# A change to a kernel

A Trainium2 kernel in raw Bass. Each change is traced through the code before it is run; then its result is given, and at the end why.

## The inputs

From the reference program:

~~~python
D_MODEL = 2048
BATCH = 1
SEQ = 256
DEPTH = 2
DEC_BATCH = 8
DEC_SEQ = 1
PAST_LEN = 2048
PAGE_SIZE = 128
MIX_WIDTH = D_MODEL
N_MEM = 256
MEM_HEADS = 4
MEM_HEAD_DIM = 128
MEM_WIDTH = MEM_HEADS * MEM_HEAD_DIM
TOK_WIDTH = MIX_WIDTH - MEM_WIDTH
FOX_HEAD_DIM = 128
FOX_HEADS = TOK_WIDTH // FOX_HEAD_DIM
RWKV_HEAD_DIM = 64
RWKV_HEADS = TOK_WIDTH // RWKV_HEAD_DIM
DECAY_LORA = 96
ICLR_LORA = 96
SHIFT_DIM = 3 * TOK_WIDTH + DECAY_LORA + ICLR_LORA
FOX_IN = 3 * TOK_WIDTH + FOX_HEADS + MEM_WIDTH + MIX_WIDTH
RWKV_IN = SHIFT_DIM + MEM_WIDTH + MIX_WIDTH
FOX_SPLITS = (TOK_WIDTH, 2 * TOK_WIDTH, 3 * TOK_WIDTH, 3 * TOK_WIDTH + FOX_HEADS, 3 * TOK_WIDTH + FOX_HEADS + MEM_WIDTH)
RWKV_SPLITS = (SHIFT_DIM, SHIFT_DIM + MEM_WIDTH)
SHIFT_SPLITS = (TOK_WIDTH, 2 * TOK_WIDTH, 3 * TOK_WIDTH, 3 * TOK_WIDTH + DECAY_LORA)
N_FOX_LAYERS = (DEPTH + 1) // 2
N_RWKV_LAYERS = DEPTH // 2
Q_BLOCK = 128
RMS_EPS = 1e-6
GN_EPS = 64e-5
NEG_INF = -1e30
~~~

The reference program's inputs, by name, type and shape:

~~~text
x_prompt: float32 [1, 256, 2048]
x_sample: float32 [8, 1, 2048]
cache_fox_k: float32 [1, 160, 128, 12, 128]
cache_fox_v: float32 [1, 160, 128, 12, 128]
cache_fox_logf: float32 [1, 160, 128, 12]
cache_mem_k: float32 [2, 8, 256, 4, 128]
cache_mem_v: float32 [2, 8, 256, 4, 128]
state_rwkv_wkv: float32 [1, 8, 24, 64, 64]
state_rwkv_shift: float32 [1, 8, 1, 4800]
page_table: int32 [8, 16]
mem_prompt: float32 [1, 256, 2048]
g_pre: float32 [2, 2048]
g_post: float32 [2, 2048]
g_mem: float32 [2, 2048]
w_mem: float32 [2, 2048, 1024]
w_o: float32 [2, 2048, 2048]
fox_w_in: float32 [1, 2048, 7180]
fox_b_f: float32 [1, 12]
rwkv_w_in: float32 [1, 2048, 7360]
rwkv_mu: float32 [1, 4800]
rwkv_w0: float32 [1, 1536]
rwkv_w_w2: float32 [1, 96, 1536]
rwkv_a0: float32 [1, 1536]
rwkv_w_a2: float32 [1, 96, 1536]
rwkv_k_k: float32 [1, 1536]
rwkv_k_a: float32 [1, 1536]
rwkv_r_k: float32 [1, 1536]
rwkv_ln_w: float32 [1, 1536]
rwkv_ln_b: float32 [1, 1536]
~~~

## The kernel

This version passes the check below. Parts that the changes do not touch are left out, as marked.

~~~python
from contextlib import ExitStack
import numpy as np
import concourse.bass as bass
from concourse import mybir
F32 = mybir.dt.float32
I32 = mybir.dt.int32
ALU = mybir.AluOpType
ACT = mybir.ActivationFunctionType
AX = mybir.AxisListType
P = 128
D = 2048
KT = D // P
NPR = 256
NS = 8
T = NPR + NS
# ... lines 16 to 24 left out
U = 256
# ... lines 26 to 33 left out
AR = 11930
# ... lines 35 to 70 left out
UNITS = [("wq", n, "q", 2 * n) for n in range(6)] + [("wqm0", n, "qm", 2 * n) for n in range(2)]
# ... lines 72 to 76 left out
    for name, unit, kind in (("wkv", 2 * n, "k"), ("wkv", 2 * n + 1, "v")):
# ... lines 78 to 99 left out
M_WO0 = 2 * len(UNITS)
UNITS += [("wo0", n, "wo", 2 * n) for n in range(8)]
M_OF = {(u[2], u[3] + t): 2 * n + t for n, u in enumerate(UNITS) for t in range(2)}
M_LORA, M_QM1, M_RKV, M_G1, M_WO1 = 88, 90, 94, 130, 146
# ... lines 104 to 109 stand in the diff
NPG = [NS if x == MS else PAGES for x in STREAMS]
KST = [sum(NPG[:n]) for n in range(N_STREAMS + 1)]
NK = KST[-1]
V_OVER = NK - KRING
K_FILLS, V_FILLS = NK // KRING, NK // VRING
# ... lines 115 to 125 left out
CST = [sum(NCH[:n]) for n in range(N_STREAMS + 1)]
# ... lines 127 to 157 left out
        for part in [(*x, n) for n in range(4)] if x[0] == "unit" else [x]:
# ... lines 159 to 162 left out
def trunk_step(nc, I, O):
    ctx = ExitStack()
    with ctx:
        def sb(name, shape, dt=F32):
            return ctx.enter_context(nc.sbuf_tensor(name, shape, dt))
        sems = {}
        def sem(name):
            if name not in sems:
                sems[name] = ctx.enter_context(nc.semaphore(name))
            return sems[name]
        xT = sb("xT", [P, KT, T])
        qT = xT
        hT = sb("hT", [P, KT, T])
        oT = sb("oT", [P, KT, T])
        gT = sb("gT", [P, KT, T])
        wring = sb("wring", [P, 2, KT * U])
# ... lines 179 to 189 left out
        arena = sb("arena", [P, AR])
# ... lines 191 to 203 left out
        psum = ctx.enter_context(nc.psum_tensor("psum", [P, 8, 512], F32))
# ... lines 205 to 226 left out
        S = r0.take(2, PAGES * FH)
# ... lines 228 to 263 left out
        sq0 = re.take(2, T)
        acc0, accg, accx, accxx, prx, inv2 = (re.take(T) for _ in range(6))
# ... lines 266 to 304 left out
        sq1, acc1 = sx[:, 0:2, :], sx[:, 2, :]
# ... lines 306 to 322 left out
        rw1 = Region(wring[:, :, :].rearrange("p a n -> p (a n)"), 2 * KT * U)
# ... lines 324 to 327 left out
        kpg = wring[:, :, :].rearrange("p a n -> p (a n)").rearrange("p (r n) -> p r n", r=NS)
        rl = Region(arena[:, late_at:late_at + 2048], 2048)
        qb1 = rl.take(3, MH * P)
        ov1 = rl.take(4 * P)
        rl2 = Region(arena[:, late2_at:late2_at + 2 * T], 2 * T)
        SM1 = rl2.take(2, 32)
        PM1 = rl2.take(96)
        mx1, dg1, ps1 = (rl2.take(32) for _ in range(3))
# ... lines 336 to 341 stand in the diff
        gpre = lambda l: gvec[:, 0, l, :]
        gpost = lambda l: gvec[:, 1, l, :]
        gmem = lambda l: gvec[:, 2, l, :]
        memv = gflat[:, 0:KT * NMEM].rearrange("p (k t) -> p k t", k=KT)
        memv0 = oT[:, :, 0:NMEM]
# ... lines 347 to 351 left out
            def do(self, ins):
                self.n += 1
                ins.then_inc(self.s, 1)
                self.eng.wait_ge(self.s, val(self.i, self.per, self.n))
# ... lines 356 to 361 left out
        near = nc.dram_tensor("near", (4, 8, BLK * BLK), F32, kind="Internal").ap()
        solvedU = nc.dram_tensor("solved_u", (4, 8, BLK * BLK), F32, kind="Internal").ap()
        solvedT = nc.dram_tensor("solved_t", (4, 8, BLK * BLK), F32, kind="Internal").ap()
        vcols = nc.dram_tensor("vcols", (2, NS, 64), F32, kind="Internal").ap()
        block = ctx.enter_context(nc.Block())
        @block.sync
        def _(sp):
            sp.dma_start(gvec[:, :, :, :].rearrange("p a l k -> p (a l k)"), I["gvec"]).then_inc(sem("vec_in"), 16)
            for c in range(4):
                sp.dma_start(xT[:, 4 * c:4 * c + 4, :], I["xT"][:, 4 * c:4 * c + 4, :]).then_inc(sem(f"x_quarter{c}"), 16)
                part = slice(4 * c * U, (4 * c + 4) * U)
                sp.dma_start(wring[:, 0, part], I["wq"][0][:, part]).then_inc(sem(f"w_quarter{c}"), 16)
            sp.dma_start(cst[:, :], I["consts"]).then_inc(sem("const_in"), 16)
            def unit(arr, index, slot, full="w_full"):
                dst = wring[:, slot, :]
                if isinstance(index, int):
                    src = arr[index]
                else:
# ... lines 380 to 385 stand in the diff
                    unit(I[name], index, u % 2, "w0_full")
                if u == 1:
                    sp.dma_start(gflat[:, 0:KT * NMEM], I["memT"].rearrange("p k t -> p (k t)")).then_inc(sem("mem_in"), 16)
                    sp.dma_start(bf[:, :], I["bf"]).then_inc(sem("vec_in2"), 16)
                    sp.dma_start(muL[:, :], I["muL"]).then_inc(sem("vec_in2"), 16)
                    sp.dma_start(lnv[:, :, :].rearrange("p a b -> p (a b)"), I["lnv"]).then_inc(sem("vec_in2"), 16)
                    sp.dma_start(shL[:, :, :], I["shL"]).then_inc(sem("vec_in2"), 16)
                if (kind, first) == ("wo", 2):
                    sp.wait_ge(sem("u_out"), 1)
# ... lines 395 to 397 left out
                    sp.dma_start(xT[:, :, :], I["xT"]).then_inc(sem("x_in2"), 16)
            sp.wait_ge(sem("p_done"), M_LORA - 2)
            for n in range(2):
                sp.dma_start(wring[:, 0, n * KT * LORA:(n + 1) * KT * LORA], I["wl"][n]).then_inc(sem("w_full0"), 16)
            sp.wait_ge(sem("p_done"), M_LORA)
            unit(I["wqm1"], 0, 1)
            def pair(index, name, dst, full):
# ... lines 405 to 409 left out
            sp.wait_ge(sem("p_done"), M_LORA + 2)
# ... lines 411 to 414 left out
            sp.wait_ge(sem("p_done"), M_QM1 + 4)
            sp.dma_start(masks, I["masks"]).then_inc(sem("masks_in"), 16)
# ... lines 417 to 429 left out
            def late_unit(v):
                sp.wait_ge(sem("p_done"), M_G1 - 3 if v == 0 else M_G1 if v < 3 else M_G1 + 2 * (v - 3) + 2)
                sp.dma_start(gunit[:, v % 3, :], I["wg1"][v] if v < 8 else I["wo1"][v - 8]).then_inc(sem(f"u_full{v % 3}"), 16)
# ... lines 433 to 444 left out
                    sp.wait_ge(sem("p_done"), M_RKV + 3 * (o + 2))
# ... lines 446 to 474 left out
            pool.wait_ge(sem("p_done"), 2)
# ... lines 476 to 492 left out
                    pool.wait_ge(sem("v_used"), n - VRING + 1)
# ... lines 494 to 502 left out
        def _(pe):
            mm = nc.tensor.matmul
            def tile(m, rhs, n):
# ... lines 506 to 510 left out
                if bank < 2:
                    pe.wait_ge(sem("p_free"), m + 1)
                for k in range(KT):
                    last = mm(psum[:, bank, 0:n], w[:, k, t * P:(t + 1) * P], rhs[:, k, 0:n], start=(k == 0), stop=(k == KT - 1))
                last.then_inc(sem("p_done"), 1)
            def half_tile(m, half, rhs, n):
                u, t, slot = m // 2, m % 2, m // 2 % 2
                if half == 0:
                    if t == 0:
                        pe.wait_ge(sem(f"w0_full{slot}"), 16 * (u // 2 + u % 2))
                    pe.wait_ge(sem("p_free"), m + 1)
# ... lines 522 to 524 left out
                if half:
                    last.then_inc(sem("p_done"), 1)
            def first_tiles():
                for c in range(4):
                    pe.wait_ge(sem(f"w_quarter{c}"), 16)
                    pe.wait_ge(sem("h_out"), c + 1)
                    for t in range(2):
# ... lines 532 to 534 left out
                        if c == 3:
                            last.then_inc(sem("p_done"), 1)
            def lora_tiles(after):
                pe.wait_ge(sem("w_full0"), 32)
                for t in range(2):
                    pe.wait_ge(sem("p_free"), M_LORA + t + 1)
                for k in range(KT):
                    if k % 4 == 0:
                        pe.wait_ge(sem("h_out"), after + k // 4 + 1)
                    for t in range(2):
                        m = M_LORA + t
                        w = wring[:, 0, t * KT * LORA:(t + 1) * KT * LORA].rearrange("p (k n) -> p k n", k=KT)
                        last = mm(psum[0:LORA, m % 2, 0:T], w[:, k, :], hT[:, k, :], start=(k == 0), stop=(k == KT - 1))
                        if k == KT - 1:
                            last.then_inc(sem("p_done"), 1)
            def memory_queries():
                for t in range(4):
# ... lines 552 to 554 left out
                    w = wring[:, slot, :].rearrange("p (k n) -> p k n", k=KT)
                    pe.wait_ge(sem("p_free"), m + 1)
                    for k in range(KT):
                        last = mm(psum[:, m % 2, 0:T], w[:, k, t % 2 * P:(t % 2 + 1) * P], hT[:, k, :], start=(k == 0), stop=(k == KT - 1))
                    last.then_inc(sem("p_done"), 1)
            def late_half(m, half):
                v, t = (m - M_G1) // 2, m % 2
                if half == 0:
                    if t == 0:
                        pe.wait_ge(sem(f"u_full{v % 3}"), 16 * (v // 3 + 1))
# ... lines 565 to 576 stand in the diff
                        pe.wait_ge(sem("n_sq"), k // 4 + 1)
                    last = mm(A[:, 0:n], ones, buf[:, k, 0:n], start=(k == 0), stop=(k == KT - 1))
                last.then_inc(sem("n_ss"), 1)
            def scores(o, keys, queries, causal):
# ... lines 581 to 623 left out
            def memory_rows(layer, h):
                pe.wait_ge(sem("p_free"), M_OF[f"m{layer}", MH + h] + 1 + 2)
                pe.wait_ge(sem(B_FREE["mr", layer, h][0]), B_FREE["mr", layer, h][1])
# ... lines 627 to 629 left out
            def value_rows(n):
                pe.wait_ge(sem("p_free"), M_OF["v", 2 * n + 1] + 1 + 2)
# ... lines 632 to 643 left out
            def step(name, *at):
                if name == "unit":
                    _, _, kind, first = UNITS[at[0]]
# ... lines 647 to 665 left out
                            pe.wait_ge(sem("p_free"), M_OF["m0", 3] + 1 + 2)
# ... lines 667 to 669 left out
                        pe.wait_ge(sem("p_free"), M_OF["k", h // 2 * 2 + 1] + 1 + 2)
                        scores(at[0], kvp[:, h % 2, 0:NPR], qT[:, h, 0:NPR], True)
                elif name == "T":
                    pe.wait_ge(sem(B_FREE["T", at[0]][0]), B_FREE["T", at[0]][1])
# ... lines 674 to 683 left out
            def spread_queries(n, c):
                x, nth = STREAMS[n], CST[n] + c
                pe.wait_ge(sem("qb_c"), nth)
                if nth < 2:
                    pe.wait_ge(sem("p_free"), M_OF["q", 4 * c + 3] + 1 + 2)
# ... lines 689 to 691 left out
                    pe.wait_ge(sem("p_free"), M_OF["qm", 3] + 1 + 2)
# ... lines 693 to 735 left out
                last.then_inc(sem("v_used"), 1)
# ... lines 737 to 742 left out
            def late_step(name, n):
                if name == "q":
                    nth = CST[-1] + n
# ... lines 746 to 761 left out
                elif name == "values":
# ... lines 763 to 772 left out
                    last.then_inc(sem("v_used"), 1)
# ... lines 774 to 778 left out
            for u in range(6):
                if u == 0:
# ... lines 781 to 783 left out
                    mm(A[:, 0:T], ones, oT[:, 4, 0:T], start=True, stop=True).then_inc(sem("n_ss"), 1)
# ... lines 785 to 805 left out
            pe.wait_ge(sem("p_free"), M_OF["q", 11] + 1 + 2)
            spread_queries(0, 2)
            for slot in range(SLOTS):
                done = V_ENDS.get(slot)
                if done is not None:
                    turn_outputs(*done)
                steps = SLOT_STEPS[slot]
                if done is not None and steps and steps[0][0] == "unit":
# ... lines 814 to 824 left out
                        denominators(n)
                for x in steps:
                    step(*x)
                for x in SPREAD_AT.get(slot, ()):
# ... lines 829 to 836 stand in the diff
            lora_tiles(8)
            memory_queries()
            def turn_of(o):
                fill, prepare, solve, late = (0 <= n < RP for n in (o + 2, o + 1, o, o - 1))
                b, a = o % 2, (o + 1) % 2
                w = runit[:, b, :].rearrange("p (k n) -> p k n", k=KT)
                def project_part(n):
                    if (o, n) in EARLY_AT:
                        late_half(M_G1 + EARLY_AT[o, n] // 2, EARLY_AT[o, n] % 2)
# ... lines 846 to 850 left out
                    if n % 4 == 0:
                        pe.wait_ge(sem("p_free"), m + 1)
# ... lines 853 to 857 left out
                    if n % 4 == 3:
                        last.then_inc(sem("p_done"), 1)
# ... lines 860 to 915 left out
                def level_d(n):
# ... lines 917 to 925 left out
                    for q in range(4):
                        x, at0, W = X[:, q // 2, :], (q % 2) * 256, Wsb[:, q * P:(q + 1) * P]
                        if n == 0:
                            U = TU16[:, q, P:2 * P]
# ... lines 930 to 986 left out
                if not prepare and fill:
                    heads = {0: "S0", 2: "T0 S1", 3: "O0", 4: "T1 S2", 5: "O1", 6: "T2 S3", 7: "O2", 8: "T3", 9: "O3"}
                    for n in range(12):
                        project_part(n)
                        for x in heads.get(n, "").split():
                            h = int(x[1])
                            nth = MH + FH + h
                            if x == "S0":
                                pe.wait_ge(sem("p_free"), M_QM1 + 4 + 2)
# ... lines 996 to 1041 left out
            pe.wait_ge(sem("lr_out"), 1)
            for o in range(-2, RP + 1):
                turn_of(o)
            for n in range(EARLY, 32):
# ... lines 1046 to 1053 stand in the diff
        def _(act):
            ac = nc.scalar.activation
            act.dma_start(wfb, I["wf"]).then_inc(sem("wf_in"), 16)
            act.sem_inc(sem("p_free"), 2)
            def tile_out(i, per, m, dst, n, func=ACT.Copy, scale=1.0, width=P, then=None):
                act.wait_ge(sem("p_done"), val(i, per, m + 1))
                ac(dst, psum[0:width, m % 2, 0:n], func, scale=scale).then_inc(sem("p_free"), 1)
            def dyn(buf, i, k):
                return buf[:, bass.ds(i + k, 1), :].rearrange("p a t -> p (a t)")
# ... lines 1063 to 1075 stand in the diff
                    act.wait_ge(sem("stored_mem"), 32)
                    act.wait_ge(sem("mr_t"), MH)
                act.wait_ge(sem("p_done"), m + 1)
                ac(kmT[:, n, :] if n < MH else mvT[:, n - MH, :], psum[:, m % 2, 0:NMEM], ACT.Copy).then_inc(sem("p_free"), 1)
                if n == 2 * MH - 1:
                    act.wait_ge(sem("p_free"), m + 1 + 2)
                    act.dma_start(O["mk"][layer], kmT[:, :, :].rearrange("p h t -> p (h t)")).then_inc(sem("stored_mem"), 16)
                    act.dma_start(O["mv"][layer], mvT.rearrange("p h t -> p (h t)")).then_inc(sem("stored_mem"), 16)
            def kv_tile(kind, m, n):
                j = n % 2
                if kind == "k" and j == 0:
# ... lines 1087 to 1089 left out
                b = 2 * (kind == "v") + j
                act.wait_ge(sem("p_done"), m + 1)
                ac(kvp[:, b, :], psum[:, m % 2, 0:T], ACT.Copy)
                ac((kS, vS)[kind == "v"][:, n, :], psum[:, m % 2, NPR:T], ACT.Copy).then_inc(sem("p_free"), 1)
                if j == 1:
                    act.wait_ge(sem("p_free"), m + 1 + 2)
# ... lines 1096 to 1104 left out
            def turned(o, causal, PTw):
                act.wait_ge(sem("at_t"), o + 1)
                act.wait_ge(sem("at_y"), o)
                if causal:
                    ac(PTw[:, 0, :], B[:, 0:NPR], ACT.Copy)
                    ac(PTw[:, 1, P:NPR], B[:, NPR + P:2 * NPR], ACT.Copy).then_inc(sem("at_pt"), 1)
                else:
                    ac(PTw[:, :, :].rearrange("p a t -> p (a t)"), B[:, :], ACT.Copy).then_inc(sem("at_pt"), 1)
            def weighed(o, dst):
                act.wait_ge(sem("at_y"), o + 1)
                ac(dst, Y[:, 0:NPR], ACT.Copy).then_inc(sem("at_o"), 1)
            def step(name, *at):
                if name == "unit":
                    _, _, kind, first = UNITS[at[0]]
                    for t in (at[1] // 2,) if at[1] % 2 else ():
# ... lines 1120 to 1124 left out
                        elif kind == "g":
                            if n == 0:
                                act.wait_ge(sem("p_done"), M_MEM1 + 1)
# ... lines 1128 to 1130 left out
                elif name == "f" and at[0] == 0:
                    act.wait_ge(sem("f_vec"), 1)
                    ac(ftmp, ftmp, ACT.Exp, scale=-1.0).then_inc(sem("f_act"), 1)
# ... lines 1134 to 1143 left out
                elif name == "mr":
                    layer, h = at
# ... lines 1146 to 1159 left out
            def queries_out(n, c):
                x, nth = STREAMS[n], CST[n] + c
# ... lines 1162 to 1172 left out
                    act.wait_ge(sem("v_used"), KST[n - 1])
# ... lines 1174 to 1180 left out
                act.wait_ge(sem("v_used"), KST[n] + (4 * part + 4 if mem else PAGES))
# ... lines 1182 to 1192 left out
            def late_step(name, n):
                if name == "q":
                    act.wait_ge(sem("qb_t"), CST[-1] + n + 1)
                    if n >= 3:
                        act.wait_ge(sem("k_used"), NK + n - 2)
                    ac(qb1[:, n % 3, :], Wp, ACT.Copy).then_inc(sem("qb_c"), 1)
# ... lines 1199 to 1201 left out
                elif name == "values":
                    act.wait_ge(sem("v_used"), NK + n + 1)
                    if n:
                        act.wait_ge(sem("ov_t"), OV_TURNS + n)
                    ac(ov1, Vp, ACT.Copy).then_inc(sem("ov_c"), 1)
                elif name == "out":
                    act.wait_ge(sem("ov_t"), OV_TURNS + n + 1)
                    src = Vp.rearrange("p (m c) -> p m c", m=4)[:, :, 0:100:33]
                    ac(o11[:, 4 * n:4 * n + 4, :], src, ACT.Copy).then_inc(sem("ov_c"), 1)
# ... lines 1211 to 1217 left out
            for u in range(6):
# ... lines 1219 to 1226 left out
                if u == 4:
                    queries_out(0, 1)
                    for nth, c in enumerate((1, 2, 0)):
                        act.wait_ge(sem("d_t"), nth + 1)
                        ac(DS.rearrange("p (n h) -> p h n", h=FH)[:, 4 * c:4 * c + 4, :],
                           (Wp, Xp, Vp)[c].rearrange("p (h n) -> p h n", h=4), ACT.Copy).then_inc(sem("lf_d"), 1)
            queries_out(0, 2)
            nth = 0
            for slot in range(SLOTS + 1):
                if slot in V_ENDS:
                    outputs_turned(*V_ENDS[slot], nth)
                    nth += 1
# ... lines 1239 to 1248 left out
                    queries_out(*x)
                if slot == MERGE_AT:
                    act.wait_ge(sem("mg_in"), 1)
                    ac(e1, e1, ACT.Exp)
# ... lines 1253 to 1259 stand in the diff
                act.wait_ge(sem("x_new"), c + 1)
                for k in range(4 * c, 4 * c + 4):
                    last = ac(hT[:, k, :], xT[:, k, :], ACT.Copy, scale=gpre(1)[:, k:k + 1])
                last.then_inc(sem("h_out"), 1)
# ... lines 1264 to 1269 left out
            ac(wlT[0:LORA, 1, :], sx[0:LORA, 1, :], ACT.Copy).then_inc(sem("lr_out"), 1)
            def turn_of(o):
# ... lines 1272 to 1279 left out
                def projected(t):
# ... lines 1281 to 1292 left out
                    act.wait_ge(sem("p_done"), m + 1)
                    ac(pb[:, t, 1:T + 1], psum[:, m % 2, 0:T], ACT.Copy)
                    ac(shout[:, 3 * (o + 2) + t, :], psum[:, m % 2, NPR - 1:T], ACT.Copy)
                    ac(pm[:, t, :], psum[:, m % 2, 0:T], ACT.Copy, scale=om[:, b, t:t + 1]).then_inc(sem("p_free"), 1)
                def level(n):
                    if solve:
                        act.wait_ge(sem("lv_w"), 3 * o + n + 1)
                        if n < 2:
                            ac(Wsb, Wp, ACT.Copy).then_inc(sem("ws_out"), 1)
                        else:
                            ac(Wsb[64:P, 0:256], Wp[64:P, 0:256], ACT.Copy).then_inc(sem("ws_out"), 1)
# ... lines 1304 to 1308 left out
                def right_side(c):
                    if solve:
                        act.wait_ge(sem("c_y"), 2 * o + c + 1)
                        ac(CT, (Y, Wp)[c][:, 0:P], ACT.Copy, scale=-1.0).then_inc(sem("ct_out"), 1)
                def right_turned(c):
                    if solve:
                        act.wait_ge(sem("c_t"), 2 * o + c + 1)
                        ac(Cn, Vp[:, c * 256:c * 256 + P], ACT.Copy).then_inc(sem("c_out"), 1)
# ... lines 1317 to 1324 left out
                if not prepare and fill:
                    own_share()
                    for x in "E0 T0 E1 p0 W0 T1 E2 W1 T2 E3 p1 W2 T3 W3 p2".split():
                        n = int(x[1])
                        nth = MH + FH + n
# ... lines 1330 to 1349 left out
                if prepare:
# ... lines 1351 to 1355 left out
                    ac(lw[:, NPR:T], lw[:, NPR:T], ACT.Exp, scale=-EXPM).then_inc(sem("ex_out"), 1)
# ... lines 1357 to 1371 left out
                if prepare:
                    act.wait_ge(sem("nm_zero"), 1)
                    act.wait_ge(sem("gm_out"), 4 * (o + 2))
                    for n in range(2):
# ... lines 1376 to 1378 left out
                        for s in range(0, P, 2 * m):
                            last = ac(NM[s:s + m, n, :, s + m:s + 2 * m], GM[s:s + m, a, :, s + m:s + 2 * m], ACT.Copy)
# ... lines 1381 to 1392 left out
            for n in range(EARLY, 32):
                if n % 2:
                    tile_out(None, 1, M_G1 + n // 2, gT[:, n // 2, :], T, func=ACT.Silu)
                if n in LATE:
# ... lines 1397 to 1403 stand in the diff
                act.dma_start(O["yT"][:, 4 * c * T:(4 * c + 4) * T], xT[:, 4 * c:4 * c + 4, :].rearrange("p k t -> p (k t)"))\
                    .then_inc(sem("stored_y"), 16)
            act.wait_ge(sem("stored_y"), 64)
            act.wait_ge(sem("stored_lf"), 16)
# ... lines 1408 to 1412 left out
        def _(dve):
            v_ = nc.vector
            tt, ts, stt = v_.tensor_tensor, v_.tensor_scalar, v_.scalar_tensor_tensor
# ... lines 1416 to 1420 left out
            def inverse_root(o, n, buf):
                dve.wait_ge(sem("n_ss"), o + 1)
                ts(buf[:, 0:n], A[:, 0:n], 1.0 / D, RMS_EPS, ALU.mult, ALU.add).then_inc(sem("n_ms"), 1)
# ... lines 1424 to 1429 left out
            def largest_score(o, causal, nm_):
# ... lines 1431 to 1442 left out
                ts(nm_, mxk, -1.0, None, ALU.mult).then_inc(sem("at_m"), 1)
# ... lines 1444 to 1450 left out
            def step(name, *at):
                if name == "f" and at[0] == 0:
# ... lines 1453 to 1459 left out
                    tt(fpT, fpT, ftmp, ALU.subtract).then_inc(sem("f_vec"), 1)
# ... lines 1461 to 1478 left out
                    dve.wait_ge(sem("p_free"), M_OF["v", FH - 1] + 1 + 2)
# ... lines 1480 to 1488 left out
                    dve.wait_ge(sem("p_free"), M_OF["g", 4 * c + 3] + 1 + 2)
# ... lines 1490 to 1542 left out
            def less_largest(n):
# ... lines 1544 to 1549 left out
                s3 = S[:, n % 2, :].rearrange("p (g h) -> p g h", h=FH)
# ... lines 1551 to 1564 left out
            def merge():
# ... lines 1566 to 1570 left out
                tt(e2, selfS, mall, ALU.subtract).then_inc(sem("mg_in"), 1)
# ... lines 1572 to 1586 left out
            def memory_samples():
# ... lines 1588 to 1598 left out
                dve.wait_ge(sem("k_used"), NK + NS)
# ... lines 1600 to 1602 left out
                ts(dg1[0:32, :], ident[0:32, 0:32], m121[0:32, 0:1], None, ALU.mult).then_inc(sem("sm_dg"), 1)
                dve.wait_ge(sem("sm_mb"), n + 1)
                tt(SM1, SM1, A[:, 256:288].unsqueeze(1).to_broadcast([P, 2, 32]), ALU.subtract).then_inc(sem("sm_sub"), 1)
                dve.wait_ge(sem("sm_e"), n + 1)
                v_.tensor_reduce(ps1, PM1[:, 0:64].rearrange("p (t c) -> p c t", t=2), AX.X, ALU.add).then_inc(sem("sm_ps"), 1)
# ... lines 1608 to 1610 left out
                ch.do(tt(oT[:, FH:KT, NPR:T], o11.rearrange("p m h -> p h m"), rden1.rearrange("p m h -> p h m"), ALU.mult))
            def gated(c):
                rows4 = slice(4 * c, 4 * c + 4)
                dve.wait_ge(sem("p_free"), M_G1 + 4 * c + 4 + 2)
                split = min(max(EARLY // 2, rows4.start), rows4.stop)
                for src, a, b in ((sg, rows4.start, split), (gT, split, rows4.stop)):
# ... lines 1617 to 1656 stand in the diff
            def residual(c, buf):
                rows4 = slice(4 * c, 4 * c + 4)
                ch.do(tt(oT[:, rows4, :], oT[:, rows4, :], buf.unsqueeze(1).to_broadcast([P, 4, T]), ALU.mult))
                return tt(xT[:, rows4, :], xT[:, rows4, :], oT[:, rows4, :], ALU.add)
            quad, total = oT[:, 0:4, :], oT[:, 4:8, :]
            for c in range(4):
                dve.wait_ge(sem(f"x_quarter{c}"), 16)
                x4 = xT[:, 4 * c:4 * c + 4, :]
                if c == 0:
                    ch.do(tt(total, x4, x4, ALU.mult))
                else:
                    ch.do(tt(quad, x4, x4, ALU.mult))
                    ch.do(tt(total, total, quad, ALU.add))
            ch.do(tt(total[:, 0:2, :], total[:, 0:2, :], total[:, 2:4, :], ALU.add))
            tt(total[:, 0, :], total[:, 0, :], total[:, 1, :], ALU.add).then_inc(sem("n_acc"), 1)
            inverse_root(0, T, rs)
            def queries_normed(n):
                m = M_OF["q", n]
                dve.wait_ge(sem("p_done"), m + 1)
                stt(qT[:, n, :], psum[:, m + 4 if 2 <= m < 4 else m % 2, 0:T], SCALE, rs, ALU.mult, ALU.mult).then_inc(sem("p_free"), 1)
# ... lines 1677 to 1695 left out
            tt(Fs, Fs, lfT, ALU.subtract).then_inc(sem("lf_fs"), 1)
# ... lines 1697 to 1706 left out
            dve.wait_ge(sem("p_done"), 12)
# ... lines 1708 to 1712 left out
            for slot in range(SLOTS):
                if FIRST <= slot < NK:
# ... lines 1715 to 1725 left out
                        largest(n)
                for x in SLOT_STEPS[slot]:
                    step(*x)
                if slot == MERGE_AT:
# ... lines 1730 to 1738 stand in the diff
            dve.wait_ge(sem("n_ms"), 3)
            dve.wait_ge(sem("n_ss"), 6)
            ch.do(tt(prx, inv2, B[:, 0:T], ALU.mult))
            ch.do(tt(prx, prx, Xp[:, 0:T], ALU.add))
# ... lines 1743 to 1746 left out
            ch.do(stt(prx, accx, 2.0, prx, ALU.mult, ALU.add))
            ch.do(ts(prx, prx, 0.0, 1.0 / D, ALU.max, ALU.mult))
            ch.do(ts(inv2, prx, RMS_EPS, None, ALU.add))
            v_.reciprocal(inv2, inv2).then_inc(sem("n_ms"), 1)
            ch.do(v_.memset(pb[:, :, 0:1], 0.0))
            def shift(x, rows_, p_, prev, mu, dst):
                p_ = p_[0:rows_, :]
                cur = p_[:, 1:T + 1]
                tt(df[0:rows_, 0:NPR], p_[:, 0:NPR], cur[:, 0:NPR], ALU.subtract)
                ch.do(tt(df[0:rows_, NPR:T], prev, cur[:, NPR:T], ALU.subtract))
# ... lines 1757 to 1759 left out
            for t in range(2):
                dve.wait_ge(sem("p_done"), M_LORA + t + 1)
                tt(pb[0:LORA, t, 1:T + 1], psum[0:LORA, (M_LORA + t) % 2, 0:T], inv2[0:LORA], ALU.mult).then_inc(sem("p_free"), 1)
            dve.wait_ge(sem("p_free"), M_LORA + 2 + 2)
# ... lines 1764 to 1767 left out
            for t in range(4):
                dve.wait_ge(sem("p_done"), M_QM1 + t + 1)
                stt(qT1[:, t, :], psum[:, (M_QM1 + t) % 2, 0:T], SCALE, inv2, ALU.mult, ALU.mult).then_inc(sem("p_free"), 1)
# ... lines 1771 to 1774 left out
            dve.wait_ge(sem("p_free"), M_QM1 + 4 + 2)
# ... lines 1776 to 1778 left out
            def turn_of(o):
# ... lines 1780 to 1787 left out
                s3 = x3(s0[:, a, :])
                zt = x3(Z[:, 0, :])
                def level(n):
                    dve.wait_ge(sem("lv_d"), 3 * o + n + 1)
                    x = X.rearrange("p b (q n) -> p (b q) n", q=2)
                    if n == 0:
                        tt(TU, TU16, x, ALU.subtract).then_inc(sem("tu_out"), 1)
                    else:
                        tt(TU[0:64, :, 0:64], TU[0:64, :, 0:64], x[0:64, :, 0:64], ALU.subtract)
                        tt(TU[:, :, P:2 * P], TU[:, :, P:2 * P], x[:, :, P:2 * P], ALU.subtract).then_inc(sem("tu_out"), 1)
# ... lines 1798 to 1800 left out
                    dve.wait_ge(sem("p_free"), M_RKV + 3 * (o + 1) + 3 + 2)
# ... lines 1802 to 1814 left out
                def decays():
# ... lines 1816 to 1818 left out
                    first = c3(cc[:, 0:NPR])[:, :, 0:64]
# ... lines 1820 to 1870 left out
                def normed():
# ... lines 1872 to 1874 left out
                    stt(oT[:, o - 1, :], yT, lnv[:, o - 1, 1:2], oT[:, o - 1, :], ALU.add, ALU.add).then_inc(sem("pair_done"), 1)
# ... lines 1876 to 1899 left out
                if prepare:
                    matrix(2)
                    matrix(3)
                    tt(zt, s3, bs(kk), ALU.mult).then_inc(sem("z_in"), 1)
# ... lines 1904 to 1909 left out
                    tt(s3, s3, zt, ALU.add).then_inc(sem("ss_out"), 1)
                    dve.wait_ge(sem("ss_out"), o + 2)
                    tt(zt, s3, bs(r), ALU.mult).then_inc(sem("z_in"), 1)
# ... lines 1913 to 1915 left out
                    v_.tensor_reduce(ys[:, a, :], x3(Z[:, 1, :]), AX.X, ALU.add).then_inc(sem("prepared"), 1)
# ... lines 1917 to 1919 left out
                if solve:
# ... lines 1921 to 1926 left out
                    ch.do(tt(ST, S0p, Xp[:, 256 + P:512], ALU.add))
                    stt(ST, ST, sc4[:, b, 3:4], blockones, ALU.mult, ALU.mult).then_inc(sem("st_out"), 1)
            dve.wait_ge(sem("masks_in"), 16)
            for o in range(-1, RP + 1):
# ... lines 1931 to 1940 stand in the diff
            dve.wait_ge(sem("n_rt"), 5)
            ch.do(v_.reciprocal(rs1, rs1))
            for c in range(4):
                residual(c, rs1).then_inc(sem("x_out"), 1)
_OUTS = {"yT": (P, KT * T), "mk": (2, P, MH * NMEM), "mv": (2, P, MH * NMEM), "fk": (P, FH * T), "fv": (P, FH * T),
         "lf": (FH, T), "sh": (P, SHT * 9), "wp": (RP, P, P), "ws": (RP, P, NS * 64)}
def kernel(**inputs):
# ... lines 1948 to 1952 left out
    def units(w, cols=U):
# ... lines 1954 to 2003 left out
    arrays, I, O = {}, {}, {}
    for n, a in A_.items():
        a = np.ascontiguousarray(a)
        arrays["in_" + n] = a
        I[n] = nc.dram_tensor("in_" + n, a.shape, mybir.dt.from_np(a.dtype), kind="ExternalInput").ap()
    for n, shape in _OUTS.items():
        O[n] = nc.dram_tensor("out_" + n, shape, F32, kind="ExternalOutput").ap()
# ... lines 2011 to 2028 left out
~~~

## The check

Each version is built for the chip and then run in the instruction-level simulator with its race detector on. The run must end, and the outputs must be finite and agree with the reference within bounds. A version can fail by a data race, a semaphore race, a deadlock, NaN or inf, wrong values, a read of memory that it has not written, or a refusal by the build. The simulator fills memory that was never written with NaN and refuses most reads of bytes that still belong to an earlier tile.

## Change 1, to the kernel above

~~~diff
--- before.py
+++ after.py
@@ -104,6 +104,15 @@
 U_LORA, U_QM1, U_G1, U_WO1 = 44, 46, 48, 56
 assert M_WO0 == 72 and 2 * len(UNITS) == M_LORA
 M_MEM1 = M_OF["m1", 7]
+TH = T // 2
+PLAIN0 = 2
+FEW = [(0, v) for v in range(PLAIN0, 8)] + [(1, v) for v in range(8)]
+FEW0 = 8 - PLAIN0
+Q1, Q2, Q4, Q6, Q5, Q7, Q3 = range(7)
+def tiles_in_turn(layer):
+    units = [(2 * v, 2 * v + 1) if layer == 0 and v < PLAIN0 else (2 * v + 1, 2 * v) for v in range(8)]
+    return [n for pair in units for n in pair]
+TILES = [tiles_in_turn(layer) for layer in range(2)]
 MS = NS
 STREAMS = (0, 1, 2, 3, 4, 5, 6, 7, MS)
 N_STREAMS = len(STREAMS)
@@ -336,6 +345,25 @@
         rden1, o11 = (rl2.take(NS, MH) for _ in range(2))
         m121 = rl2.take(1)
         gunit = kvr[:, 0:3 * KT * U].rearrange("p (r n) -> p r n", r=3)
+        wsum = wring[:, :, :].rearrange("p a (s k n) -> p a s k n", s=4, k=KT // 2)
+        tsum = hT[:, :, :].rearrange("p k t -> p (k t)").rearrange("p (s k t) -> p s k t", s=4, k=KT // 2)
+        u1, u2, u3, u4 = (arena[:, n * TH:(n + 1) * TH] for n in range(4))
+        def few_slot(i):
+            layer, v = FEW[i]
+            return (v - PLAIN0) % 3 if layer == 0 else (v + 8) % 3
+        def few_full(i):
+            layer, v = FEW[i]
+            return (sem(f"g_full{few_slot(i)}"), 16 * ((v - PLAIN0) // 3 + 1)) if layer == 0 else \
+                (sem(f"u_full{few_slot(i)}"), 16 * ((v + 8) // 3 + 1))
+        def few_weights(i):
+            w = gunit[:, few_slot(i), :].rearrange("p (k n) -> p k n", k=KT)
+            lo, hi = w[:, 0:KT // 2, :], w[:, KT // 2:KT, :]
+            return lo[:, :, 0:P], hi[:, :, 0:P], lo[:, :, P:U], hi[:, :, P:U]
+        def few_inputs():
+            lo, hi = gT[:, 0:KT // 2, :], gT[:, KT // 2:KT, :]
+            return lo[:, :, 0:TH], lo[:, :, TH:T], hi[:, :, 0:TH], hi[:, :, TH:T]
+        def few_bank(i, q):
+            return psum[:, 2 + 3 * (i % 2) + q // 3, q % 3 * TH:(q % 3 + 1) * TH]
         LATE = {n + EARLY: ("q", n) for n in range(NS)}
         LATE.update({21: ("max", 0), 22: ("spread", 0), 23: ("values", 0), 24: ("den", 0), 25: ("out", 0), 27: ("values", 1),
                      29: ("out", 1)})
@@ -380,6 +408,13 @@
                     src = arr[bass.ds(index, 1)].rearrange("a p n -> (a p) n")
                 sp.dma_start(dst[:, 0:src.shape[1]], src).then_inc(sem(f"{full}{slot}"), 16)
             for u, (name, index, kind, first) in enumerate(UNITS):
+                if kind == "wo" and index >= PLAIN0:
+                    sp.wait_ge(sem("v_used"), NK)
+                    if index >= PLAIN0 + 3:
+                        sp.wait_ge(sem("p_done"), M_WO0 + 2 * (index - 3) + 2)
+                    slot = (index - PLAIN0) % 3
+                    sp.dma_start(gunit[:, slot, :], I[name][index]).then_inc(sem(f"g_full{slot}"), 16)
+                    continue
                 if u >= 2:
                     sp.wait_ge(sem("p_done"), 2 * u - 2)
                 if u:
@@ -565,12 +600,37 @@
                     pe.wait_ge(sem("p_free"), m + 1)
                 w = gunit[:, v % 3, :].rearrange("p (k n) -> p k n", k=KT)
                 for k in range(8 * half, 8 * half + 8):
-                    if m == M_WO1 and k % 4 == 0:
-                        pe.wait_ge(sem("u_out"), 2 + k // 4)
-                    last = mm(psum[:, m % 2, 0:T], w[:, k, t * P:(t + 1) * P], (hT if m < M_WO1 else gT)[:, k, :],
+                    last = mm(psum[:, m % 2, 0:T], w[:, k, t * P:(t + 1) * P], hT[:, k, :],
                               start=(k == 0), stop=(k == KT - 1))
                 if half:
                     last.then_inc(sem("p_done"), 1)
+            def few_products(i):
+                layer, v = FEW[i]
+                a11, a12, a21, a22 = few_weights(i)
+                b11, b12, b21, b22 = few_inputs()
+                s1, s2, s3, s4 = (wsum[:, i % 2, n, :, :] for n in range(4))
+                t1, t2, t3, t4 = (tsum[:, n, :, :] for n in range(4))
+                pe.wait_ge(*few_full(i))
+                if i >= 2:
+                    pe.wait_ge(sem("y_out"), 2 * (i - 1))
+                def product(q, w, x):
+                    for k in range(KT // 2):
+                        last = mm(few_bank(i, q), w[:, k, :], x[:, k, :], start=(k == 0), stop=(k == KT // 2 - 1))
+                    return last
+                if i == FEW0:
+                    pe.wait_ge(sem("u_out"), 3)
+                product(Q1, a11, b11)
+                if i == FEW0:
+                    pe.wait_ge(sem("u_out"), 5)
+                product(Q2, a12, b21)
+                pe.wait_ge(sem("t_sum"), 4 * (layer + 1))
+                product(Q4, a22, t4)
+                pe.wait_ge(sem("w_sum"), 4 * i + 3)
+                product(Q6, s2, t2).then_inc(sem("few_y"), 1)
+                product(Q5, s1, t1)
+                product(Q7, s3, t3).then_inc(sem("few_y"), 1)
+                pe.wait_ge(sem("w_sum"), 4 * i + 4)
+                product(Q3, s4, b22).then_inc(sem("p_done"), 2)
             def sum_squares(o, buf, n):
                 for k in range(KT):
                     if k % 4 == 0:
@@ -829,8 +889,10 @@
                     spread_queries(*x)
             turn_outputs(*V_ENDS[SLOTS])
             pe.wait_ge(sem("u_out"), 1)
-            for m in range(M_WO0, M_WO0 + 16):
+            for m in range(M_WO0, M_WO0 + 2 * PLAIN0):
                 tile(m, gT, T)
+            for i in range(FEW0):
+                few_products(i)
             for n, (out, total) in enumerate(((Xp, accxx), (A, acc0), (B, accg), (Wp, accx))):
                 pe.wait_ge(sem("n_acc"), n + 2)
                 mm(out[:, 0:T], ones, total, start=True, stop=True).then_inc(sem("n_ss"), 1)
@@ -1046,8 +1108,8 @@
                 late_half(M_G1 + n // 2, n % 2)
                 if n in LATE:
                     late_step(*LATE[n])
-            for n in range(32):
-                late_half(M_WO1 + n // 2, n % 2)
+            for i in range(FEW0, FEW0 + 8):
+                few_products(i)
             pe.wait_ge(sem("n_acc"), 6)
             mm(A[:, 0:T], ones, acc1, start=True, stop=True).then_inc(sem("n_ss"), 1)
         @block.scalar
@@ -1063,13 +1125,21 @@
             def root(o, buf):
                 act.wait_ge(sem("n_ms"), o + 1)
                 ac(buf, buf, ACT.Sqrt).then_inc(sem("n_rt"), 1)
-            def output_tile(layer, m, n):
-                sq, nth = (sq0, sq1)[layer], 16 * layer + n
-                act.wait_ge(sem("p_done"), m + 1)
-                ac(oT[:, n, :], psum[:, m % 2, 0:T], ACT.Copy, scale=gpost(layer)[:, n:n + 1])
-                if n >= 2:
+            def output_tile(layer, j):
+                sq, nth, n = (sq0, sq1)[layer], 16 * layer + j, TILES[layer][j]
+                if layer == 0 and j < 2 * PLAIN0:
+                    m = M_WO0 + j
+                    act.wait_ge(sem("p_done"), m + 1)
+                    ac(oT[:, n, :], psum[:, m % 2, 0:T], ACT.Copy, scale=gpost(layer)[:, n:n + 1])
+                    if j >= 2:
+                        act.wait_ge(sem("sq_used"), nth - 1)
+                    ac(sq[:, j % 2, :], psum[:, m % 2, 0:T], ACT.Square).then_inc(sem("p_free"), 1)
+                    return
+                act.wait_ge(sem("y_out"), j - 2 * PLAIN0 + 1 if layer == 0 else 2 * FEW0 + j + 1)
+                if j >= 2:
                     act.wait_ge(sem("sq_used"), nth - 1)
-                ac(sq[:, n % 2, :], psum[:, m % 2, 0:T], ACT.Square).then_inc(sem("p_free"), 1)
+                ac(sq[:, j % 2, :], oT[:, n, :], ACT.Square)
+                ac(oT[:, n, :], oT[:, n, :], ACT.Copy, scale=gpost(layer)[:, n:n + 1]).then_inc(sem("p_free"), 1)
             def memory_tile(layer, m, n):
                 if layer and n == 0:
                     act.wait_ge(sem("at_s"), MH)
@@ -1253,7 +1323,7 @@
                     ac(e2, e2, ACT.Exp).then_inc(sem("mg_e"), 1)
             act.wait_ge(sem("u_out"), 1)
             for n in range(16):
-                output_tile(0, M_WO0 + n, n)
+                output_tile(0, n)
             act.wait_ge(sem("n_ms"), 3)
             ac(rsx, inv2, ACT.Sqrt).then_inc(sem("n_rt"), 1)
             for c in range(4):
@@ -1397,7 +1467,7 @@
                     late_step(*LATE[n])
             act.wait_ge(sem("u_out"), 5)
             for n in range(16):
-                output_tile(1, M_WO1 + n, n)
+                output_tile(1, n)
             root(4, rs1)
             for c in range(4):
                 act.wait_ge(sem("x_out"), c + 1)
@@ -1617,40 +1687,91 @@
                     if a < b:
                         last = tt(gT[:, a:b, :], oT[:, a:b, :], src[:, a:b, :], ALU.mult)
                 last.then_inc(sem("u_out"), 1)
-            def output_sums(layer, n):
-                nth = 16 * layer + n
+            def input_sums(layer, part):
+                b11, b12, b21, b22 = few_inputs()
+                t1, t2, t3, t4 = (tsum[:, n, :, :] for n in range(4))
+                done = lambda n: dve.wait_ge(sem("t_sum"), 4 * layer + n)
+                if part == 0:
+                    tt(t1, b12, b11, ALU.subtract).then_inc(sem("t_sum"), 1)
+                    return
+                done(1)
+                tt(t2, b22, t1, ALU.subtract).then_inc(sem("t_sum"), 1)
+                done(2)
+                tt(t4, b21, t2, ALU.subtract).then_inc(sem("t_sum"), 1)
+                tt(t3, b22, b12, ALU.subtract).then_inc(sem("t_sum"), 1)
+            def weight_sums(i):
+                layer, v = FEW[i]
+                a11, a12, a21, a22 = few_weights(i)
+                s1, s2, s3, s4 = (wsum[:, i % 2, n, :, :] for n in range(4))
+                dve.wait_ge(*few_full(i))
+                if layer == 0 or v >= 2:
+                    dve.wait_ge(sem("p_done"), (M_WO0, M_WO1)[layer] + 2 * (v - 1))
+                tt(s1, a21, a22, ALU.add).then_inc(sem("w_sum"), 1)
+                tt(s3, a11, a21, ALU.subtract).then_inc(sem("w_sum"), 1)
+                dve.wait_ge(sem("w_sum"), 4 * i + 1)
+                tt(s2, s1, a11, ALU.subtract).then_inc(sem("w_sum"), 1)
+                dve.wait_ge(sem("w_sum"), 4 * i + 3)
+                tt(s4, a12, s2, ALU.subtract).then_inc(sem("w_sum"), 1)
+            def joined(i):
+                layer, v = FEW[i]
+                y0, y1 = oT[:, 2 * v, :], oT[:, 2 * v + 1, :]
+                q = lambda n: few_bank(i, n)
+                dve.wait_ge(sem("few_y"), 2 * i + 1)
+                ch.do(v_.tensor_copy(u1, q(Q1)))
+                ch.do(tt(u2, u1, q(Q6), ALU.add))
+                tt(y0[:, 0:TH], u1, q(Q2), ALU.add)
+                dve.wait_ge(sem("few_y"), 2 * i + 2)
+                ch.do(tt(u3, u2, q(Q7), ALU.add))
+                tt(y1[:, 0:TH], u3, q(Q4), ALU.add)
+                tt(y1[:, TH:T], u3, q(Q5), ALU.add).then_inc(sem("y_out"), 1)
+                ch.do(tt(u4, u2, q(Q5), ALU.add))
+                dve.wait_ge(sem("p_done"), (M_WO0, M_WO1)[layer] + 2 * v + 2)
+                tt(y0[:, TH:T], u4, q(Q3), ALU.add).then_inc(sem("y_out"), 1)
+            def few_units(layer):
+                first = PLAIN0 if layer == 0 else 0
+                for v in range(first, 8):
+                    i = FEW.index((layer, v))
+                    if v < 7:
+                        weight_sums(i + 1)
+                    for j in (2 * v - 2, 2 * v - 1) if v else ():
+                        output_sums(layer, j)
+                    joined(i)
+                for j in (14, 15):
+                    output_sums(layer, j)
+            def output_sums(layer, j):
+                nth, n = 16 * layer + j, TILES[layer][j]
                 if layer == 0:
                     x = xT[:, n, :]
-                    if n == 0:
+                    if j == 0:
                         ch.do(tt(accxx, x, x, ALU.mult))
                     else:
                         ch.do(tt(prx, x, x, ALU.mult))
                         last = tt(accxx, accxx, prx, ALU.add)
-                        if n == 15:
+                        if j == 15:
                             last.then_inc(sem("n_acc"), 1)
                         else:
                             ch.do(last)
-                dve.wait_ge(sem("p_free"), (M_WO0, M_WO1)[layer] + n + 1 + 2)
-                s, total = (sq0, sq1)[layer][:, n % 2, :], (acc0, acc1)[layer]
-                last = v_.tensor_copy(total, s) if n == 0 else tt(total, total, s, ALU.add)
+                dve.wait_ge(sem("p_free"), (M_WO0, M_WO1)[layer] + j + 1 + 2)
+                s, total = (sq0, sq1)[layer][:, j % 2, :], (acc0, acc1)[layer]
+                last = v_.tensor_copy(total, s) if j == 0 else tt(total, total, s, ALU.add)
                 if layer:
                     last.then_inc(sem("sq_used"), 1)
                     dve.wait_ge(sem("sq_used"), nth + 1)
                     return
-                if n == 15:
+                if j == 15:
                     last.then_inc(sem("n_acc"), 1)
                 g = gsq[:, n:n + 1]
-                last = ts(accg, s, g, None, ALU.mult) if n == 0 else stt(accg, s, g, accg, ALU.mult, ALU.add)
+                last = ts(accg, s, g, None, ALU.mult) if j == 0 else stt(accg, s, g, accg, ALU.mult, ALU.add)
                 last.then_inc(sem("sq_used"), 1)
                 dve.wait_ge(sem("sq_used"), nth + 1)
-                if n == 15:
+                if j == 15:
                     dve.sem_inc(sem("n_acc"), 1)
-                if n == 0:
+                if j == 0:
                     ch.do(tt(accx, xT[:, n, :], oT[:, n, :], ALU.mult))
                 else:
                     ch.do(tt(prx, xT[:, n, :], oT[:, n, :], ALU.mult))
                     last = tt(accx, accx, prx, ALU.add)
-                    if n == 15:
+                    if j == 15:
                         last.then_inc(sem("n_acc"), 1)
                     else:
                         ch.do(last)
@@ -1730,9 +1851,14 @@
                     merge()
             memory_outputs()
             tt(gT[:, FH:KT, NPR:T], oT[:, FH:KT, NPR:T], gT[:, FH:KT, NPR:T], ALU.mult).then_inc(sem("u_out"), 1)
+            dve.wait_ge(sem("u_out"), 1)
+            input_sums(0, 0)
+            input_sums(0, 1)
+            weight_sums(0)
             dve.wait_ge(sem("x_in2"), 16)
-            for n in range(16):
-                output_sums(0, n)
+            for j in range(2 * PLAIN0 - 2):
+                output_sums(0, j)
+            few_units(0)
             dve.wait_ge(sem("n_ss"), 4)
             ch.do(ts(inv2, A[:, 0:T], 1.0 / D, RMS_EPS, ALU.mult, ALU.add))
             v_.reciprocal(inv2, inv2).then_inc(sem("n_ms"), 1)
@@ -1931,10 +2057,16 @@
                 turn_of(o)
             dve.wait_ge(sem("pair_done"), RP)
             memory_samples()
-            for c in range(4):
-                gated(c)
-            for n in range(16):
-                output_sums(1, n)
+            weight_sums(FEW0)
+            gated(0)
+            gated(1)
+            dve.wait_ge(sem("u_out"), 3)
+            input_sums(1, 0)
+            gated(2)
+            gated(3)
+            dve.wait_ge(sem("u_out"), 5)
+            input_sums(1, 1)
+            few_units(1)
             dve.sem_inc(sem("n_acc"), 1)
             dve.wait_ge(sem("n_ss"), 7)
             ts(rs1, A[:, 0:T], 1.0 / D, RMS_EPS, ALU.mult, ALU.add).then_inc(sem("n_ms"), 1)
~~~

### Trace

1. The hunks in order.
 - Constants: TH=132, PLAIN0=2, FEW (6+8 units), bank order Q1,Q2,Q4,Q6,Q5,Q7,Q3, TILES.
 - Views: wsum over wring, tsum over hT, u1..u4 over arena 0:528, few_bank over banks 2..7.
 - SP: output units 2..7 of layer 0 go to gunit on g_full0..2.
 - PE: late_half loses its M_WO1 case; few_products increments few_y and p_done (+2); both output loops change.
 - ACT: output_tile waits on y_out and works in oT.
 - DVE: input_sums (t_sum), weight_sums (w_sum), joined (y_out), few_units, a reordered output_sums, a new order around `gated`.

2. Is the algebra right? Rows of A are output tiles and its columns are K halves. s1=a21+a22, s2=s1-a11, s3=a11-a21, s4=a12-s2; t1=b12-b11, t2=b22-t1, t3=b22-b12, t4=b21-t2. The last is the negative of the usual T4, so y1's left half is u3+Q4. y0 left = Q1+Q2, y0 right = Q1+Q6+Q5+Q3, y1 right = Q1+Q6+Q7+Q5. All four agree with the seven-product scheme.

3. Shapes. wsum: 4096/(4*8)=128 columns. tsum: 16*264/(4*8)=132. Three products of 132 fp32 make 396, within a 512-element bank. Bank base is 2 or 5; with q//3 up to 2 the banks are 2..4 and 5..7. Each product starts after the former one in its bank has stopped, so clearing the written bits of the bank harms no open sum.

4. Weight slots, layer 0. Unit v=2 goes to slot 0, v=5 back to slot 0 after `M_WO0 + 2 * (index - 3) + 2` = 72+6 = 78, which is unit 2's p_done. That p_done sits on Q3, behind w_sum 4*i+4, so the DVE reads of the unit are over too. The `continue` skips nothing for index 1, so the xT reload at first=2 remains.

5. wsum in wring. i=0 (v=2) waits p_done 74: plain unit 0 is done with slot 0. i=1 waits 76: slot 1 is free. i=2 (v=4) waits 78: unit v=2 is finished. The LoRA load of slot 0 waits M_LORA-2=86, which is v=6, i=4, the last user of half 0. Slot 1 waits 88, which is v=7, i=5. These close.

6. Can the start of layer 0 deadlock? DVE does weight_sums(0) on p_done 74; PE tiles 72, 73 need only u_out 1, their weights and earlier p_free. ACT frees j=0,1 without sq_used. DVE then does output_sums 0,1 (p_free 75, 76), weight_sums(1) on p_done 76, output_sums 2,3, then joined(0) on few_y 1. PE meanwhile waits g_full0, t_sum 4, w_sum 3. No cycle.

7. y_out. The first increment of joined follows y1's right half; the second follows y0's. TILES gives (2v+1, 2v), and ACT at j=4 waits 1, at j=5 waits 2; in layer 1 j=0 waits 13. The last, j=15, waits 28 = 2*14. few_products(2) waits y_out 2, so joined(0) has left banks 2..4. The counts fit.

8. The order within one unit against banks. The PE lines are `product(Q6, s2, t2).then_inc(sem("few_y"), 1)`, then `product(Q5, s1, t1)` and `product(Q7, s3, t3)`. Q6, Q5, Q7 are 3, 4, 5, so q//3 = 1 for all three: for i=0 that is bank 3, columns 0:132, 132:264, 264:396. DVE waits `few_y` >= 2*i+1, copies Q1 from bank 2, then runs `tt(u2, u1, q(Q6), ALU.add)`, a read of bank 3. Does anything keep PE off bank 3 during it? PE goes from Q6 straight into 16 matmuls of Q5 and Q7 with no wait. The PSUM page of the Trainium skill counts a TensorE write and a VectorE read in one bank and quadrant as a collision even at disjoint columns, and asks for guarding by bank. This is an unordered pair, repeated for all 14 units. By contrast Q1 and Q2 lie in the first bank, which PE has left, and Q3 lies in the third.

9. hT as tsum in layer 1. `input_sums(1, 0)` writes t1 = hT k tiles 0..3 (1056 elements). PE reads hT for the gate tiles M_G1..M_G1+15 in late_half up to n=31. What has DVE seen before it? weight_sums(6) waits u_full2 >= 48, which is late unit 8, loaded after p_done M_G1+12. gated(1) waits p_free M_G1+4+4+2, which is 8 tiles. u_out 3 is DVE's own count. memory_samples needs the late "out" of n=29, which PE does after tile 14. Tile 15, halves n=30 and n=31, is ordered by none of these; only gated(3), with p_free M_G1+18, would cover it, and that comes after the write. Half 30 reads hT[:,0:8,:], overlapping t1. So DVE's write and PE's read of hT[:,0:4,:] have no order on the printed lines. DVE may in time be later, since four weight sums and two gatings come first, but no wait says so.

10. hT in layer 0: the sums follow u_out 1 and the waits on g tiles in printed lines such as `M_OF["g", 4 * c + 3] + 1 + 2`. The exact last reader of hT and the arena map under u1..u4 are left out, so nothing is held against them.

11. Same-engine chains: s2 waits 4*i+1, s4 waits 4*i+3, t2 waits 1 and t4 waits 2 above the base, and u1..u4 go through ch.do. w_sum, t_sum and y_out are incremented by DVE alone, few_y by PE alone. Each VectorE instruction in joined has at most one PSUM input, which the Trainium skill requires. These close.

12. Weighing. Arithmetic, counts and slots hold. Two unordered pairs remain: DVE's read of Q6 beside PE's writes of Q5 and Q7 in the same bank, first met at i=0, and DVE's t1 write over hT while gate tile 15 is unordered. The bank conflict comes first and happens in nearly any schedule. Both would be reported as a data race.

Verdict before the run: it fails with a data race (chance of passing: 5 in 100).

### Result

The version failed with a data race.

~~~text
PsumBankConflict: PSUM bank conflict (core 0): DVE READ(psum) and the earlier PE WRITE(psum) both use PSUM bank 3, partitions 0-31, and nothing orders them: the earlier instruction is PE instruction #2277 and engine DVE is only synchronized with PE instructions through #2261.
Prior Instruction I-7296 :  PE Matmult out=[dt.float32@psum_set+1800:[[4096, 128], [1, 132]]] in=[dt.float32@hT_set+3036:[[4224, 128], [1, 132]], dt.float32@wring_set+2944:[[8192, 128], [1, 128]]] start_tensor_calc=False stop_tensor_calc=True tile_size=(128, 128) tile_position=(0, 0)  update:S[few_y]++1
Current Instruction I-14586 : DVE TensorTensor wait:S[dve_step]>=85 out=[dt.float32@arena_set+132:[[11930, 128], [1, 132]]] in=[dt.float32@arena_set:[[11930, 128], [1, 132]], dt.float32@psum_set+1536:[[4096, 128], [1, 132]]] op=AluOpType.add  update:S[dve_step]++1
~~~

## Trying a fix

Step 8 found this. PE #2277 is Q7's last matmul of unit 0, at 1800; DVE has waited only for Q6's last, #2261, and reads Q6 at 1536. Reading Q6 after `few_y` 2*i+2 suffices. Step 9's `hT` overlap needs `p_done` M_WO1 before `input_sums(1, 0)`.

~~~diff
--- before.py
+++ after.py
@@ -1719,7 +1719,7 @@
                 dve.wait_ge(sem("few_y"), 2 * i + 1)
                 ch.do(v_.tensor_copy(u1, q(Q1)))
-                ch.do(tt(u2, u1, q(Q6), ALU.add))
                 tt(y0[:, 0:TH], u1, q(Q2), ALU.add)
                 dve.wait_ge(sem("few_y"), 2 * i + 2)
+                ch.do(tt(u2, u1, q(Q6), ALU.add))
                 ch.do(tt(u3, u2, q(Q7), ALU.add))
                 tt(y1[:, 0:TH], u3, q(Q4), ALU.add)
@@ -2062,4 +2062,5 @@
             gated(1)
             dve.wait_ge(sem("u_out"), 3)
+            dve.wait_ge(sem("p_done"), M_WO1)
             input_sums(1, 0)
             gated(2)
~~~

Before the second `few_y` DVE now reads only Q1 and Q2 in the first bank; afterwards PE writes only Q3 in the third. Gate tile 15 itself brings `p_done` to M_WO1 and needs none of the new sums, so neither wait closes a cycle. The counts stay as they were. The remaining risk is a hidden overlap of `u1` to `u4` in `arena`, or of `wsum` in layer 1, with buffers on left-out lines. Chance of passing: 75 in 100.

The patched version passed the check.

The run tested the moved Q6 add and the added wait for `hT` together; neither was tested alone, and the patched version was not run on a chip. The patch cures the fault and gives up the Q6 add beside Q5 and Q7. "afterwards PE writes only Q3 in the third" is false: PE may also start the next unit's products in the other three banks. "unit 0" is index i=0, which is v=2.

## Why change 1 failed

The rule that decides the case stands in the PSUM page of the Trainium skill: two engines may not use one bank and quadrant unordered, even at disjoint columns. On a chip (not run) an overlap raises an error and mostly gives the reader wrong data. Before the change, output tiles alternated between banks 0 and 1; `p_done` came with a tile's last matmul, and a wait on `p_free` kept PE out of a bank until its reader had finished.

The trace in hindsight. The forecast before the first run was right, and by the reported cause; step 8 decided it and holds. Step 9's second fault, t1 written over hT while gate tile 15 is unordered, was not shown by the failing run. The patched version closes it: 146 = M_G1 + 16 covers every gate tile. Step 9's account of `memory_samples` leaned on lines partly left out. Step 10's doubts about the last layer 0 reader of hT and the arena map stay open on the printed lines; the patched version drew no report on them.

To carry over. When several products are packed into one PSUM bank and a semaphore releases a reader after some of them, list the matmuls the PE issues next and check that none writes the bank and quadrant being read, whatever the columns, unless a wait orders it after the read.
